# A change to a kernel

A Trainium2 kernel in raw Bass. Each change is traced through the code before it is run; then its result is given, and at the end why.

## The inputs

From the reference program:

~~~python
D_MODEL = 1024
BATCH = 1
SEQ = 1024
DEPTH = 1
GRID_W = 64
CTX_LEN = 256
HEAD_DIM = 64
W_SC = D_MODEL // 4
W_NA = D_MODEL // 2
NA_HEADS = W_NA // HEAD_DIM
W_CF = D_MODEL // 4
D_MIX = W_SC + W_NA + W_CF
SC_K = 3
CF_K = 31
NA_ROWS = 8
NA_COLS = 16
NORM_EPS = 1e-6
LN_EPS = 1e-5
PROJ_SIZES = [W_SC] * 4 + [W_NA] * 4 + [W_CF] * 3
PROJ_SPLITS = [int(s) for s in np.cumsum(PROJ_SIZES)[:-1]]
D_PROJ = int(sum(PROJ_SIZES))
_first_inputs = first_inputs
_narrow_inputs = first_inputs
A_HEADS = 4
A_HEAD_DIM = 64
A_WIDTH = A_HEADS * A_HEAD_DIM
IDX_HEADS = 4
IDX_DIM = 64
TOPK_MAX = 256
B_GROUPS = 4
B_WIDTH = 256
B_GROUP_DIM = B_WIDTH // B_GROUPS
CHUNK = 128
C_HEADS = 4
C_HEAD_DIM = 32
C_V_DIM = 2 * C_HEAD_DIM
C_WIDTH = C_HEADS * C_V_DIM
N_BRANCH = 3
D_FF = 4 * D_MODEL
Q_BLOCK = 128
EPS = 1e-6
NEG = -1e30
N_IN = sum(IN_SIZES)
_first_inputs_2 = second_inputs
_narrow_inputs_2 = second_inputs
BRANCH_WIDTH = 512
ATTN_HEADS = 8
ATTN_KV_HEADS = 2
WINDOW = 128
def setup_inputs(seed=0):
    out = dict(first_inputs(seed))
    for name, value in second_inputs(seed + 1).items():
        if name != "x":
            out[name + "_2"] = value
    for name, value in third_inputs(seed + 2).items():
        if name != "x":
            out[name + "_3"] = value
    return out
def setup_inputs(seed=0):
    import zlib
    import numpy as np
    out = dict(_drawn_inputs(seed))
    spreads = {}
    factors = {'ctx': 8.0, 'c_ctx': 8.0, 'diff_lambda_2': 26.744, 'attn_sinks_3': 6.074, 'ssd_D_3': 7.962}
    for name, (base, spread) in spreads.items():
        noise = np.random.default_rng([zlib.crc32(name.encode()), seed]).standard_normal(out[name].shape)
        drawn = base * np.exp(spread * noise) if base else spread * noise
        out[name] = __import__('jax').numpy.asarray(drawn.astype(out[name].dtype))
    for name, factor in factors.items():
        out[name] = (out[name] * factor).astype(out[name].dtype)
    return out
~~~

## The kernel

This version passes the check below. Parts that the changes do not touch are left out, as marked.

~~~python
from contextlib import ExitStack
from itertools import chain
import numpy as np
import concourse.bass as bass
from concourse import mybir
ALU = mybir.AluOpType
ACT = mybir.ActivationFunctionType
F32 = mybir.dt.float32
BF16 = mybir.dt.bfloat16
I32 = mybir.dt.int32
F32R = mybir.dt.float32r
AX = mybir.AxisListType.X
NEG = -1.0e30
D = 1024
S = 1024
NT = 8
KT = 8
class Lane:
# ... lines 19 to 21 left out
    def wait_ge(self, sem, value):
        if self.passed.get(sem.num, 0) < value:
            self.e.wait_ge(sem, value)
            self.passed[sem.num] = value
# ... lines 26 to 28 left out
    def all_of(self, events):
        for sem, value in events:
            self.wait_ge(sem, value)
# ... lines 32 to 41 left out
        u.full = self.prev = (u.bank.s_full, u.bank.fills)
# ... lines 43 to 53 left out
    def at(self, k):
        return self.sem, self.base + k
# ... lines 56 to 68 left out
        self.before, self.free = (bank.s_free, bank.uses - 1), (bank.s_free, bank.uses)
        self.full = None
# ... lines 71 to 74 left out
        self.banks, self.at = list(banks), 0
# ... lines 76 to 78 left out
        self.at = (i + 1) % len(self.banks)
# ... lines 80 to 82 left out
        self.slot, self.buf, self.w, self.src, self.there, self.before = slot, buf, view, src, there, before
# ... lines 84 to 86 left out
        self.src, self.kt, self.cols, self.slots = src.rearrange("(k p) c -> p k c", p=128), kt, cols, slots
        self.before = [b for i in slots for b in p.slast[i]]
        self.there = [p.expect(f"slot_{i}") for i in slots]
        use, free = p.closes + 2 * len(p.announced), max([b.closed for b in self.before])
        self.at = max(p.chunks[-1].at if p.chunks else 0, min(use, max(free + 1, use - 3)))
# ... lines 92 to 103 left out
        self.U, self.K = {}, {}
class Prog:
    def __init__(self, nc, ctx, a):
# ... lines 107 to 110 left out
        engines = {"T": nc.tensor, "V": nc.vector, "A": nc.scalar, "G": nc.gpsimd}
# ... lines 112 to 115 left out
        self.lanes = [{k: Lane(e, None if k == "T" else self.sem(f"{names[k]}_{strand}"), passed[k], chunks[k])
# ... lines 117 to 126 left out
    def expect(self, name):
        self.loads[name] = self.loads.get(name, 0) + 16
        return self.sem(name), self.loads[name]
    def ends(self):
        return [x.prev for lanes in self.lanes for x in lanes.values() if x.prev]
    def sb(self, ctx, shape, dt=F32):
        self.n += 1
        place = -(-self.nc.sbuf_base // 32) * 32
        buf = ctx.enter_context(self.nc.sbuf_tensor(f"t{self.n}", shape, dt))
        self.places[buf.name] = place
        return buf
    def rounded(self, buf, shape, skip=0, dt=F32R):
        self.n += 1
        return self.nc.alloc_sbuf_tensor_at(f"t{self.n}", shape, dt, offset=self.places[buf.name] + skip)
    def slot(self):
        order = [(self.wat + j) % len(self.wbuf) for j in range(len(self.wbuf))]
# ... lines 143 to 162 left out
        self.low, self.high = [self.rounded(self.wbuf[0], [128, 4, 1024], q) for q in (0, 16384)]
# ... lines 164 to 189 left out
    def sp_chunks(self, upto=None):
        while self.nloaded < min(len(self.chunks), len(self.chunks) if upto is None else upto):
            c = self.chunks[self.nloaded]
            for b in c.before:
                self.sp.wait_ge(*b.done)
            for q, i in enumerate(c.slots):
                n = c.cols // len(c.slots)
                dst = self.raw[:, i, 0:c.kt * n].rearrange("p (k c) -> p k c", k=c.kt)
                self.nc.sync.dma_start(dst, c.src[:, :, q * n:q * n + n]).then_inc(c.there[q][0], 16)
            self.nloaded += 1
# ... lines 200 to 219 left out
    p.xt = p.sb(ctx, [128, NT, D])
# ... lines 221 to 243 left out
def mm(T, out, pairs, start=True, stop=True):
# ... lines 245 to 274 left out
def run(steps):
    for _ in steps:
        pass
def rest(n):
    for _ in range(n):
        yield
def pe_section_T(p, s, T, name, src, cols, ready, hT=None, kt=KT, w=None):
# ... lines 282 to 299 left out
def pe_section_N(p, s, T, name, src, cols, ready, kt=KT, w=None):
# ... lines 301 to 315 left out
def pe_split_T(p, s, T, name, src, cols, ready, h=None):
# ... lines 317 to 336 left out
def pe_split_N(p, s, T, name, src, cols, ready, h=None):
# ... lines 338 to 359 left out
def act_splits(p, A):
    for c in due(p, A):
        n = c.size()
        for q, i in enumerate(c.slots):
# ... lines 364 to 366 left out
            A.e.activation(p.high[:, i, 0:n], p.raw[:, i, 0:n], ACT.Copy).then_inc(*A.give(p.s_whigh))
def pool_splits(p, G):
    for c in due(p, G):
        n = c.size()
        for q, i in enumerate(c.slots):
            G.wait_ge(*p.s_whigh.at(c.count - len(c.slots) + q + 1))
            G.e.tensor_tensor(p.low[:, i, 0:n], p.raw[:, i, 0:n], p.high[:, i, 0:n].bitcast(F32), ALU.subtract
# ... lines 374 to 377 left out
def on_split_T(p, s, name, cols, L, empty, splits=None):
    for c in range((cols + 127) // 128):
        for h in range(2):
            yield from rest(KT - 1)
# ... lines 382 to 385 left out
def on_split_N(p, s, name, L, empty, splits=None):
    for t in range(NT):
        yield from rest(KT // 2 - 1)
# ... lines 389 to 392 left out
def on_section_T(s, name, cols, empty):
    for c in range((cols + 127) // 128):
        for h in range(2):
            yield from rest(KT - 1)
            empty(c, h, s.U[name, c, h])
            yield
def on_section_N(s, name, empty):
    for t in range(NT):
        yield from rest(KT // 2 - 1)
        empty(t, s.U[name, t])
        yield
def nothing(*_):
# ... lines 405 to 407 left out
class Norm:
    def __init__(self, p, name, n, x, ready, junk, bufs, dest, g=None, last_g=None, loaded=(), wait=(), pair=False,
                 after=None, spilled=None):
        self.spilled = spilled
        self.n, self.x, self.ready, self.junk, self.bufs, self.dest = n, x, ready, junk, bufs, dest
        self.g, self.last_g, self.loaded, self.wait, self.pair = g, last_g, loaded, wait, pair
        self.after = after
        self.steps = 5 if last_g is not None else 3
        self.U, self.K = {}, {}
        of = "context" if after is not None else "norm"
        self.s_sq2, self.s_root2, self.s_scaled = [p.sig(f"{of}_{x}") for x in ("squares", "root", "scaled")]
        if last_g is not None:
            self.s_sq1, self.s_root1, self.s_x = p.sig("last_squares"), p.sig("last_root"), p.sig("last_scaled")
        if pair:
            self.s_high = p.sig("norm_high")
# ... lines 423 to 430 left out
def pe_norm(N, t, k, p, T):
    if k < N.steps - 1:
        return
    b = N.bufs[t % 2]
# ... lines 435 to 439 left out
def dve_norm(N, t, k, p, V):
# ... lines 441 to 445 left out
    if k == N.steps - 2:
        q, b = p.sm[:, 8 + t:9 + t], N.bufs[t % 2]
# ... lines 448 to 451 left out
        elif N.after is not None:
# ... lines 453 to 458 left out
    if k == N.steps - 1 and N.pair:
        for h in range(2):
            u = N.U[t, h]
            high, low = [d[:, h * 4:h * 4 + 4, t, :] for d in N.dest]
            if N.spilled:
                V.wait_ge(*N.spilled[t])
            V.wait_ge(*N.s_high.at(2 * t + h + 1))
            v.tensor_tensor(low, split(u.x[:, :], 128), high.bitcast(F32), ALU.subtract).then_inc(*V.free(u))
def act_norm(N, t, k, p, A):
# ... lines 468 to 481 left out
    if k == N.steps - 1:
        for h in range(2):
# ... lines 484 to 486 left out
            out = A.give(N.s_high) if N.pair else A.free(u)
# ... lines 488 to 501 left out
class Branches:
    def __init__(self, p, order, kt, cols, gate_src, weight_src, outs):
        self.order, self.kt, self.cols, self.gate_src, self.weight_src, self.outs = order, kt, cols, gate_src, weight_src, outs
        self.U = {}
        self.t_out = [p.expect(f"gate_out_{i % len(outs)}") for i in range(48)]
        self.s_high, self.s_rest, self.s_parts = p.sig("branch_high"), p.sig("first_branch_rest"), p.sig("branch_parts")
        self.pieces = [(ch, br, h, c) for ch in range(D // cols) for br in order for h in range(2)
# ... lines 509 to 520 stand in the diff
            if piece[1] != self.order[0]:
                n += 1
                self.added[i] = n
    def sum_split(self, p, mlow, mhigh):
        self.mlow, self.mhigh = mlow, mhigh
        self.s_mhigh, self.s_mparts = p.sig("sum_high"), p.sig("sum_parts")
        self.whole = [i for i, piece in enumerate(self.pieces) if piece[1] == self.order[2]]
    def of(self, x, i):
        ch, _, h, c = self.pieces[i]
# ... lines 530 to 538 left out
def rest_of_gates(gates):
    yield from rest(len(gates) * 2 * KT)
def act_gates(p, B, A, gates):
    for g in gates:
        def empty(c, h, u):
            i, n = 2 * g + h, len(B.outs)
            A.wait_ge(*u.full)
            if i >= n:
                A.wait_ge(*B.t_out[i - n])
            A.e.activation(B.outs[i % n], u.x[:, :], ACT.Copy).then_inc(*A.free(u))
            A.own()
            A.e.dma_start(p.gd[i], B.outs[i % n]).then_inc(B.t_out[i][0], 16)
        yield from on_split_T(p, B, ("gate", g), 128, A, empty, act_splits)
def act_high_parts(B, A, br, rows):
    for k in rows:
        A.e.activation(B.high[br][k], B.y[br][k], ACT.Copy).then_inc(*A.give(B.s_high))
    yield
def pool_gates(p, G, gates):
    for g in gates:
        for h in range(2):
# ... lines 559 to 568 stand in the diff
    def rows(i, w, ks):
# ... lines 570 to 576 stand in the diff
    for i, (ch, br, h, c) in enumerate(B.pieces):
        if (h, c) == (0, 0):
            w = p.chunk(B.weight_src(br, ch), B.kt, B.cols)
        if i == 0:
            T.wait_ge(*p.s_wlow.at(w.count))
            for j in range(4):
                B.U[j] = p.g.next()
                T.wait_ge(*B.U[j].before)
                rows(j, w, range(B.kt // 2))
        elif i >= 4:
# ... lines 587 to 589 left out
        rows(i, w, range(B.kt // 2 if i < 4 else 0, B.kt)).then_inc(*T.fill(B.U[i]))
# ... lines 591 to 595 left out
def dve_products(p, B, V, split_sum):
    v = V.e
    V.all_of(B.begin)
    def left(n, k):
        br = B.order[n]
        V.wait_ge(*B.s_high.at(n * B.kt + k + 1))
        v.tensor_tensor(B.low[br][k], B.y[br][k], B.high[br][k].bitcast(F32), ALU.subtract).then_inc(*V.give(B.s_parts))
    def sum_left(i):
        if split_sum and i in B.whole:
# ... lines 605 to 611 stand in the diff
        V.wait_ge(*u.full)
        V.wait_ge(*B.s_gate.at(i + 1))
        v.tensor_tensor(b if i in B.added else B.of(B.m, i), b, u.x[:, :], ALU.mult).then_inc(*V.free(u))
        if i < B.kt:
            left(2, i)
# ... lines 617 to 619 left out
def act_products(p, B, A, split_sum):
# ... lines 621 to 627 left out
    for i in range(48):
        b = B.bufs[i % len(B.bufs)]
        A.wait_ge(*B.t_in[i])
        a.activation(b, b, ACT.Sigmoid).then_inc(*A.give(B.s_gate))
        if i < B.kt:
            br = B.order[2]
            a.activation(B.high[br][i], B.y[br][i], ACT.Copy).then_inc(*A.give(B.s_high))
# ... lines 635 to 639 left out
def pool_products(p, B, G):
    G.all_of(B.begin)
    pool_splits(p, G)
    for i in range(48):
        if i in B.added:
            m = B.of(B.m, i)
            G.wait_ge(*B.U[i].free)
            G.e.tensor_tensor(m, m, B.bufs[i % len(B.bufs)], ALU.add).then_inc(*G.give(B.s_sum))
        if B.last_col(i):
            closed(p, G, pool_splits)
def sp_products(p, B, SP, beside):
    n, per = len(B.bufs), 2 * B.cols // 128
    for i, (ch, br, h, c) in enumerate(B.pieces):
        j = (B.order.index(br) * 8 + ch * (B.cols // 128) + c) * 2 + h
# ... lines 654 to 664 stand in the diff
            while upto < min(now + 4, len(p.chunks)) and not any(b in p.chunks[now + 1:] for b in p.chunks[upto].before):
                upto += 1
            p.sp_chunks(upto)
        beside(i)
    p.sp_chunks()
def pe_out(p, B, o, T, src, marks, after):
    n, first, four, all_parts = marks
    for ch in range(4):
        w = p.chunk(src[:, ch * 256:ch * 256 + 256], KT, 256)
        def rows(t, ks):
            ts = slice(t * 128, t * 128 + 128)
            for k in ks:
                ins = three(T, o.U[ch, t].x[:, 0:256], (B.mhigh[:, k, ts], B.mlow[:, k, ts]),
                            (w.row(p.high, k), w.row(p.low, k)), k == 0, k == KT - 1)
            return ins
        T.wait_ge(*p.s_wlow.at(w.count))
        if ch == 0:
            T.wait_ge(*B.s_mparts.at(first))
            for t in range(4):
                o.U[ch, t] = p.g.next()
                T.wait_ge(*o.U[ch, t].before)
                rows(t, range(n))
        for t in range(NT):
            ahead = ch == 0 and t < 4
            if not ahead:
# ... lines 690 to 692 left out
            rows(t, range(n if ahead else 0, KT)).then_inc(*T.fill(o.U[ch, t]))
# ... lines 694 to 702 left out
    off, at = {}, 0
# ... lines 704 to 709 left out
    at, m = p.off[name]
# ... lines 711 to 713 left out
def block1(p):
    with ExitStack() as c1:
        s = Stage()
        s.qT, s.kT = [p.sb(c1, [128, 4, S]) for _ in range(2)]
        s.vv, s.gg = [p.sb(c1, [128, NT, 512]) for _ in range(2)]
        s.aT, s.cT = [p.sb(c1, [128, 2, S]) for _ in range(2)]
# ... lines 720 to 737 left out
def modulate(p, s, c2):
    s.cs = p.sb(c2, [128, 16])
    s.ctx_in = s.vv[:, 0:4, :].rearrange("p (t a) b -> p t (a b)", t=2)
    s.rows = s.gg[0:2, 0:4, :].rearrange("p a b -> p (a b)")
    s.t_x = [p.expect(f"x{t}") for t in range(NT)]
    s.t_ctx = [p.expect(f"y{t}") for t in range(2)]
    s.t_gate = p.expect("z0")
    s.s_silu, s.s_csb, s.s_ab = p.sig("silu_c"), p.sig("c_over_columns"), p.sig("scale_and_shift")
    bufs = [s.t1024[:, q, :] for q in range(2)]
    s.N = Norm(p, "x", NT, p.xt, lambda t: [s.t_x[t]], s.junk, bufs, p.hT)
    s.Nc = Norm(p, "ctx", 2, s.ctx_in, lambda t: [s.t_ctx[t]], s.junk, bufs, s.hcT, after=s.N)
# ... lines 749 to 754 left out
def pe_modulate(p, s, T):
    T.wait_ge(*p.t_const)
    cs2 = s.cs[:, :].rearrange("p (w k) -> p k w", w=2)
    for i in range(8):
        s.N.round(i, pe_norm, p, T)
        w = p.weight(p.a["w_ada"][0, :, i * 256:i * 256 + 256], KT, 256)
        if i % 4 == 0:
            u = s.U["rows", i // 4] = p.s.next()
# ... lines 763 to 774 left out
    for q in range(2):
        T.wait_ge(*s.U["rows", q].free)
    for n in range(16):
        ins = T.e.transpose(u.x[:, 2 * n:2 * n + 2], s.rows[:, n * 128:n * 128 + 128], p.ident[0:2, 0:2])
    ins.then_inc(*T.fill(u))
def dve_modulate(p, s, V):
# ... lines 781 to 791 left out
    u = s.U["rows", 0]
    V.wait_ge(*u.full)
    v.tensor_copy(s.rows[:, 0:1024], u.x[0:2, :]).then_inc(*V.free(u))
# ... lines 795 to 811 left out
def act_modulate(p, s, A):
# ... lines 813 to 824 left out
    a.activation(s.rows[:, 1024:2048], u.x[0:2, :], ACT.Copy).then_inc(*A.free(u))
# ... lines 826 to 838 left out
def sp_modulate(p, s, SP):
    for t in range(NT):
        SP.e.dma_start(p.xt[:, t, :], p.a["x"][0, t * 128:t * 128 + 128, :]).then_inc(s.t_x[t][0], 16)
# ... lines 842 to 934 left out
def mix1(p, s, c2):
# ... lines 936 to 940 left out
    s.begin = p.ends()
# ... lines 942 to 945 left out
    first, second = p.lanes[0], p.lanes[1]
# ... lines 947 to 1260 left out
    def __init__(self, p, operands, wh, src, begin, t_x, gate=None):
        self.src, self.begin, self.t_x, self.gate = src, begin, t_x, gate
        self.operands = [(m, p.rounded(m, m.shape), hi) for m, hi in operands]
        self.pairs = [(hi[:, k, :], lo[:, k, :]) for m, lo, hi in self.operands for k in range(m.shape[1])]
        self.ahead = [p.weight(src[:, ch * 256:ch * 256 + 256], KT, 256) for ch in range(4)]
        self.lows = [p.rounded(w.buf, [128, KT, 256]) for w in self.ahead]
        self.highs = [*wh, wh[0], p.rounded(self.ahead[0].buf, [128, KT, 256])]
        self.U, self.K = {}, {}
# ... lines 1269 to 1290 left out
def dve_add_out(p, o, V, after):
    v = V.e
    def weight(ch):
        h, l = o.highs[ch][:, :, :], o.lows[ch][:, :, :]
        V.wait_ge(*o.s_whigh.at(ch + 1))
        v.tensor_tensor(l, o.ahead[ch].w, h.bitcast(F32), ALU.subtract).then_inc(*V.give(o.s_w))
# ... lines 1297 to 1334 left out
def act_add_out(p, o, A, after, beside=None):
    a = A.e
    def weight(ch):
        A.wait_ge(*o.ahead[ch].there)
        if ch >= 2:
            A.wait_ge(*o.U[0, NT - 1].full)
        a.activation(o.highs[ch][:, :, :], o.ahead[ch].w, ACT.Copy).then_inc(*A.give(o.s_whigh))
# ... lines 1342 to 1360 left out
def out1(p, s, c2):
# ... lines 1362 to 1364 left out
    s.begin = p.ends()
    s.t_g = [p.expect("z0"), p.expect("z1")]
    t_x = [p.expect(f"x{t}") for t in range(NT)]
    high = [p.rounded(s.gg, [128, 2, S]), p.rounded(s.vv, [128, 4, S]), p.rounded(s.gg, [128, 2, S], 8 * S)]
# ... lines 1369 to 1372 left out
    N = Norm(p, "x", NT, p.xt, lambda t: [o.K["x", t]], s.t1024[:, 0, :], [b0, b1], p.h, s.g2, s.fg, s.t_g, pair=True,
# ... lines 1374 to 1381 left out
    for src, kt, cols in first2(p):
# ... lines 1383 to 1396 left out
class Keys:
    def __init__(self, p, s):
        self.raw = p.rounded(s.t512b, [128, KT, 68], 0, F32)
        self.high, self.low = p.rounded(s.vc, [128, KT, 68]), p.rounded(s.kcT, [128, KT, 68])
        self.there, self.s_high, self.s_low = p.expect("y0"), p.sig("key_weights_high"), p.sig("key_weights_rest")
        self.rows, self.s_rows = s.t1024[0:68, 1, :], p.sig("key_rows")
        self.u, self.tiles = p.s.next(), p.s.next()
        self.half = []
        self.full = []
def pe_keys(p, ki, N, h, rows, T):
# ... lines 1407 to 1410 left out
    for k in rows:
        ins = three(T, split(ki.u.x[0:68, hs], 128), (ki.high[:, k, :], ki.low[:, k, :]),
# ... lines 1413 to 1416 left out
def pe_keys_turned(p, ki, h, T):
    T.wait_ge(*ki.tiles.before)
    T.wait_ge(*(ki.u.free if h else ki.s_rows.at(1)))
    for t in range(4 * h, 4 * h + 4):
        ins = T.e.transpose(ki.tiles.x[:, t * 128:t * 128 + 68], ki.rows[:, t * 128:t * 128 + 128], p.ident[0:68, 0:68])
    ins.then_inc(*T.fill(ki.tiles, h == 1))
    ki.full.append(ki.tiles.full)
def act_keys_out(ki, h, A):
    hs = slice(h * 512, h * 512 + 512)
    A.wait_ge(*ki.half[h])
    A.e.activation(ki.rows[:, hs], ki.u.x[0:68, hs], ACT.Copy).then_inc(*(A.free(ki.u) if h else A.give(ki.s_rows)))
def act_keys(ki, A):
    A.wait_ge(*ki.there)
    A.e.activation(ki.high[:, :, :], ki.raw[:, :, :], ACT.Copy).then_inc(*A.give(ki.s_high))
def pool_keys(ki, G):
    G.wait_ge(*ki.s_high.at(1))
    G.e.tensor_tensor(ki.low[:, :, :], ki.raw[:, :, :], ki.high[:, :, :].bitcast(F32), ALU.subtract
                      ).then_inc(*G.give(ki.s_low))
def sp_out1(p, s, ki, N, t_x, t_spill, SP):
# ... lines 1436 to 1441 left out
    for t in range(NT):
        SP.e.dma_start(p.xt[:, t, :], p.a["x"][0, t * 128:t * 128 + 128, :]).then_inc(t_x[t][0], 16)
    for t in range(NT):
        if t == NT - 1:
            p.sp_chunks()
        SP.wait_ge(*N.s_x.at(t + 1))
        SP.e.dma_start(p.xd[t * 128:t * 128 + 128, :], p.xt[:, t, :]).then_inc(t_spill[t][0], 16)
# ... lines 1449 to 1459 left out
def host_vec(inp):
    rows = []
    for v in V_CAT:
        n, c = v.split()
        rows.append(np.asarray(inp[n]).reshape(int(c), 128))
    return np.ascontiguousarray(np.concatenate(rows, 0).T)
def first2(p):
    return [(p.a["w_in_2"][0][:, c0:c0 + 128], KT, 128) for c0 in (768, 896)]
def block2(p, th):
    s = Stage()
    s.th, s.begin = th, p.ends()
    s.win = p.a["w_in_2"][0]
    s.wb = [p.a[f"w_branch_{n}_2"][0] for n in "abc"]
    with ExitStack() as c1:
        s.aqT, s.iqT, s.cqT, s.ckT = [p.sb(c1, [128, 2, S]) for _ in range(4)]
# ... lines 1475 to 1477 left out
    p.xt, p.hT = p.hT, p.xt
    p.hh, p.hl = p.rounded(p.hT, [128, KT, S]), p.sb(p.ctx, [128, KT, S], F32R)
    return mlp(p, s.B, s.t_x, p.ends())
def mix2(p, s, c2):
    s.cv, s.u, s.v = [p.sb(c2, [128, NT, 256]) for _ in range(3)]
    s.kiT, widest = [p.sb(c2, [128, S]) for _ in range(2)]
    s.ybT = p.sb(c2, [128, 2, S])
    s.av = s.v
    s.akT = s.u[:, :, :].rearrange("p t c -> p (t c)").rearrange("p (k s) -> p k s", k=2)
    s.rb = [p.sb(c2, [128, 512]) for _ in range(2)]
    select_buffers(p, s, c2, widest)
    s.P1 = [p.sb(c2, [128, S]) for _ in range(2)]
    P2 = p.sb(c2, [128, 2, S])
    s.P2 = [P2[:, q, :] for q in range(2)]
    s.gs = [p.sb(c2, [128, 512]) for _ in range(2)]
    s.pt = [p.sb(c2, [128, 4, 128]) for _ in range(3)]
# ... lines 1494 to 1497 left out
    s.s1, s.s2, s.rat, s.amx, s.asum = [p.sb(c2, [128, 8]) for _ in range(5)]
# ... lines 1499 to 1501 left out
    s.wsT, s.dl, s.sg_g, s.sg_b, s.gsub = [p.sb(c2, n) for n in ([128, 4, 128], [128, 128], [128, 256], [128, 256],
                                                                 [128, 64])]
    s.sqd = p.sb(c2, [128, 256])
    s.kn = s.P1[0][:, :].rearrange("p (t c) -> p t c", c=128)
    s.t_c = [p.expect(f"y{i}") for i in range(6)]
    s.parts, s.pt_done, s.p1_done = {}, [], []
    B = s.B = Branches(p, (1, 2, 0), 2, 512, lambda br, n: s.win[:, 2372 + br * D + n * 128:2500 + br * D + n * 128],
# ... lines 1509 to 1515 stand in the diff
    s.s_vroot, s.s_vnormed, s.s_sgu = p.sig("gate_roots"), p.sig("gate_normed"), p.sig("gated_units")
    one, two, three_ = p.lanes
    pe_mix2(p, s, one["T"], two["T"], three_["T"])
    for br in (1, 2):
        p.announce(B.weight_src(br, 0), 2, 512)
    dve_mix2(p, s, one["V"], two["V"], three_["V"])
    act_mix2(p, s, one["A"], two["A"], three_["A"])
    pool_mix2(p, s, one["G"], two["G"], three_["G"])
    sp_mix2(p, s, p.sp)
# ... lines 1525 to 1531 stand in the diff
    for ch in range(2):
        p.announce(p.a["w_out_2"][0][:, ch * 256:ch * 256 + 256], KT, 256)
    dve_products(p, B, one["V"], True)
    act_products(p, B, one["A"], True)
# ... lines 1536 to 1543 left out
def pe_turn_weights(p, s, T, key, P, nblk):
    s.parts[key] = []
    for g in range(0, nblk, 4):
# ... lines 1547 to 1550 left out
        s.parts[key].append((len(s.pt_done), m, u))
        s.pt_done.append(None)
    s.p1_done.append(u.full)
def act_turned(s, A, key):
    for i, m, u in s.parts[key]:
# ... lines 1556 to 1559 left out
def pe_times_values(p, s, T, key, po, out, values, last):
    g, n = 0, len(s.parts[key])
    for j, (i, m, u) in enumerate(s.parts[key]):
# ... lines 1563 to 1573 left out
def pe_mix2(p, s, T, Td, Tf):
    T.all_of(s.begin)
    th, win, flags = s.th, s.win, set()
# ... lines 1577 to 1581 left out
    for g in range(2):
        u = s.U["kt", g] = p.g.next()
        T.wait_ge(*u.before)
        T.wait_ge(*s.s_knormed.at(NT))
        turn(p, T, u, [s.kn[:, g * 4 + b, :] for b in range(4)]).then_inc(*T.fill(u))
# ... lines 1587 to 1593 stand in the diff
def until(flags, *names):
    while not flags.issuperset(names):
        yield
def selected(flags, n):
    if n % 4 == 0 and n >= 8:
        yield from until(flags, ("index", n // 4))
def picking(batch, flags):
    yield from rest(2 + 31 * len(batch))
    for i in batch:
        yield from rest(2)
# ... lines 1604 to 1608 left out
def pe_index2(p, s, T, flags):
    T.wait_ge(*s.U["iq", 1, 1].free)
    T.wait_ge(*s.U["kt", 1].free)
    for batch in BATCHES:
        for i, k0, m, h in index_units(batch):
# ... lines 1614 to 1616 left out
            mm(T, u.x[:, 0:m], [(s.iqT[hp:hp + 64, h // 2, i * 128:i * 128 + 128], s.kiT[hp:hp + 64, k0:k0 + m])]
# ... lines 1618 to 1620 left out
def pe_diff_scores(p, s, T, n):
    i, h = n // 4, n % 4
    for c in range(2):
# ... lines 1624 to 1626 left out
        pe_scores(T, u, s.cqT[b:b + 32, h // 2, i * 128:i * 128 + 128], s.ckT[b:b + 32, h // 2, :], (i + 1) * 128)
def pe_diff2(p, s, T):
    for c in range(2):
        T.wait_ge(*s.U["cq", c, 1].free)
        T.wait_ge(*s.U["ck", c, 1].free)
    for t in (NT - 2, NT - 1):
        T.wait_ge(*s.U["cv", t].free)
    pe_diff_scores(p, s, T, 0)
    yield
    for n in range(4 * NT):
        i, h = n // 4, n % 4
        yield
        T.wait_ge(*s.s_p.at(n + 1))
        pe_turn_weights(p, s, T, ("diff", n), s.P1[n % 2], i + 1)
        yield
        if n + 1 < 4 * NT:
            pe_diff_scores(p, s, T, n + 1)
            yield
        if h == 0:
            po = s.U["diff_o", i] = p.po.take()
            T.wait_ge(*po.before)
        pe_times_values(p, s, T, ("diff", n), po, po.x[:, h * 64:h * 64 + 64],
                        lambda b: s.cv[:, b, h * 64:h * 64 + 64], h == 3)
        yield
        if h < 3:
            continue
        yield
        yield
        u = s.U["diff_out", i] = p.g.next()
        T.wait_ge(*u.before)
        T.wait_ge(*s.s_out.at(i + 1))
        turn(p, T, u, [s.osb[:, b * 128:b * 128 + 128] for b in range(2)]).then_inc(*T.fill(u))
        if i < NT - 1:
            yield
    yield
def pe_filler2(p, s, T, flags):
    th, win = s.th, s.win
    yield from pe_split_N(p, s, T, "sv", win[:, 1348:1604], 256, th)
    yield from both(rest(NT), pe_split_N(p, s, T, "su", win[:, 1092:1348], 256, th), 4.0)
    T.wait_ge(*s.s_ws.at(1))
    for t in range(NT):
        u = s.U["sgu", t] = p.g.next()
        T.wait_ge(*u.before)
        T.wait_ge(*s.s_vnormed.at(t + 1))
        for g in range(4):
            ins = mm(T, u.x[:, g * 64:g * 64 + 64], [(s.wsT[:, g, :], s.v[:, t, g * 64:g * 64 + 64])])
# ... lines 1673 to 1680 left out
    yield from pe_split_N(p, s, T, "av", win[:, 512:768], 256, th)
    flags.add("av")
def pe_attend_scores(p, s, T, n):
    i, h = n // 4, n % 4
    b = (h % 2) * 64
    u = s.U["attend", n] = p.s.next()
    T.wait_ge(*u.before)
    pe_scores(T, u, s.aqT[b:b + 64, h // 2, i * 128:i * 128 + 128], s.akT[b:b + 64, h // 2, :], (i + 1) * 128)
def pe_attend2(p, s, T, flags):
    T.wait_ge(*s.U["av", NT - 1].free)
    pe_attend_scores(p, s, T, 0)
    pe_attend_scores(p, s, T, 1)
    yield
    for n in range(4 * NT):
        i, h = n // 4, n % 4
        T.wait_ge(*s.U["attend", n].free)
        pe_turn_weights(p, s, T, ("attend", n), s.P1[n % 2], i + 1)
        yield
        if n + 2 < 4 * NT:
            yield from selected(flags, n + 2)
            pe_attend_scores(p, s, T, n + 2)
            yield
        if h == 0:
            po = s.U["attend_o", i] = p.po.take()
            T.wait_ge(*po.before)
        pe_times_values(p, s, T, ("attend", n), po, po.x[:, h * 64:h * 64 + 64],
                        lambda b: s.av[:, b, h * 64:h * 64 + 64], h == 3)
        yield
        if h < 3:
            continue
        yield
        u = s.U["attend_out", i] = p.g.next()
        T.wait_ge(*u.before)
        T.wait_ge(*s.U["attend_o", i].free)
        turn(p, T, u, [s.osb[:, b * 128:b * 128 + 128] for b in range(2)]).then_inc(*T.fill(u))
        yield
def dve_mix2(p, s, V, Vd, Vf):
# ... lines 1718 to 1750 left out
    for name, dst in (("cq", s.cqT), ("ck", s.ckT)):
# ... lines 1752 to 1755 left out
                v.tensor_scalar(half(dst, c, 0), u.x[:, :], 32.0 ** -0.5, None, ALU.mult).then_inc(*V.free(u))
            else:
                v.tensor_copy(half(dst, c, 0), u.x[:, :]).then_inc(*V.free(u))
    for t in range(0, NT, 2):
        u = s.U["cv", t]
# ... lines 1761 to 1767 stand in the diff
    q = s.q = Stage()
    s.sc = {i: p.sb(c2, [128, (i + 1) * 128]) if i < 7 else widest for i in range(2, NT)}
    s.notsel = {i: p.rounded(s.sc[i - 1], [128, (i + 1) * 128], 0, BF16) for i in range(3, NT)}
    s.notsel[2] = p.sb(c2, [128, 3 * 128], BF16)
    q.unread = [[p.rounded(s.sc[7], [128, S], skip, BF16) for skip in (0, 2048)],
                [p.rounded(b, [128, S], 0, BF16) for b in s.rb]]
    q.ties = [(s.sc[6][:, :], s.sc[5][:, :]), (s.kiT[:, :], s.iqT[:, 0, :])]
    q.written = []
    small = p.sb(c2, [128, 60])
    q.least, q.span, q.count, q.sign, q.T, q.need = [small[:, a:a + 6] for a in range(0, 36, 6)]
# ... lines 1778 to 1789 left out
def dve_index2(p, s, V, flags):
# ... lines 1791 to 1793 left out
    for x, batch in enumerate(BATCHES):
        for i, k0, m, h in index_units(batch):
            sc, r, wt = s.sc[i][:, k0:k0 + m], s.rb[n % 2][:, 0:m], s.iw[:, i, h:h + 1]
# ... lines 1797 to 1811 left out
def dve_count(s, V, x, i, than, op):
    q = s.q
    k = len(q.written)
    if k >= 2:
        V.wait_ge(*q.written[k - 2])
    V.e.tensor_scalar(q.unread[x][k % 2][:, 0:(i + 1) * 128], s.sc[i][:, :], than, 0.0, op, ALU.add,
                      accum_out=q.count[:, i - 2:i - 1]).then_inc(*V.step())
    q.written.append(V.prev)
# ... lines 1820 to 1863 left out
        T, need, (tie, rank) = q.T[:, c:c + 1], q.need[:, c:c + 1], [b[:, 0:nk] for b in q.ties[x]]
# ... lines 1865 to 1893 left out
def dve_diff2(p, s, V):
    v = V.e
    dve_diff_scores(p, s, V, 0)
    yield
    for n in range(4 * NT):
        i, h = n // 4, n % 4
        nk = (i + 1) * 128
        r, p1, p2 = s.rat[:, n % 4:n % 4 + 1], s.P1[n % 2], s.P2[n % 2]
        V.wait_ge(*s.U["diff", n, 1].free)
        v.reciprocal(r, s.s2[:, n % 8:n % 8 + 1]).then_inc(*V.step())
        V.own()
        v.tensor_scalar(r, r, s.s1[:, n % 8:n % 8 + 1], s.lam[:, 0:1], ALU.mult, ALU.mult).then_inc(*V.step())
        V.own()
        v.scalar_tensor_tensor(p1[:, 0:nk], p2[:, 0:nk], r, p1[:, 0:nk], ALU.mult, ALU.add).then_inc(*V.give(s.s_p))
        s.K["diff_p", n] = V.prev
        yield
        yield
        if n + 1 < 4 * NT:
            dve_diff_scores(p, s, V, n + 1)
            yield
        yield
        if h < 3:
            continue
        u, o3 = s.U["diff_o", i], split(s.osb[:, :], 64)
        v.reciprocal(s.rinv, s.s1[:, 4 * (i % 2):4 * (i % 2) + 4]).then_inc(*V.step())
        V.own()
        V.wait_ge(*u.full)
        if i:
            V.wait_ge(*s.U["diff_out", i - 1].full)
        v.tensor_tensor(o3, split(u.x[:, 0:256], 64), bc_heads(s.rinv, 64), ALU.mult).then_inc(*V.free(u))
        V.own()
        v.tensor_tensor(s.sqd[:, :], s.osb[:, :], s.osb[:, :], ALU.mult).then_inc(*V.step())
        V.own()
        v.tensor_reduce(s.rms4, split(s.sqd[:, :], 64), AX, ALU.add).then_inc(*V.step())
        s.K["squares", i] = V.prev
        yield
        V.wait_ge(*s.s_sq.at(i + 1))
        v.tensor_tensor(o3, o3, bc_heads(s.rms4, 64), ALU.mult).then_inc(*V.step())
        V.own()
        v.tensor_tensor(o3, o3, bc_over(s.gsub[:, :], 4), ALU.mult).then_inc(*V.give(s.s_out))
        yield
        if i < NT - 1:
            yield
    yield
def dve_filler2(p, s, V, flags):
# ... lines 1939 to 1957 left out
    for t in range(NT):
        u = s.U["sgu", t]
# ... lines 1960 to 1968 left out
    yield from on_split_N(p, s, "av", V, nothing)
    flags.add("av")
def dve_attend_scores(p, s, V, n):
    v, i, x = V.e, n // 4, s.U["attend", n].x
    nk = (i + 1) * 128
    V.wait_ge(*s.U["attend", n].full)
# ... lines 1975 to 1982 left out
def dve_attend2(p, s, V, flags):
    v = V.e
    dve_attend_scores(p, s, V, 0)
    dve_attend_scores(p, s, V, 1)
    yield
    for n in range(4 * NT):
        i, h = n // 4, n % 4
        yield
        if n + 2 < 4 * NT:
            yield from selected(flags, n + 2)
            dve_attend_scores(p, s, V, n + 2)
            yield
        yield
        if h < 3:
            continue
        u = s.U["attend_o", i]
        V.wait_ge(*s.U["attend", n].free)
        v.reciprocal(s.rinv, s.asum[:, 4 * (i % 2):4 * (i % 2) + 4]).then_inc(*V.step())
        V.own()
        V.wait_ge(*u.full)
        V.wait_ge(*(s.U["attend_out", i - 1] if i else s.U["diff_out", NT - 1]).full)
        v.tensor_tensor(split(s.osb[:, :], 64), split(u.x[:, 0:256], 64), bc_heads(s.rinv, 64), ALU.mult
                        ).then_inc(*V.free(u))
        yield
        yield
def act_mix2(p, s, A, Ad, Af):
# ... lines 2009 to 2012 left out
    for c in range(2):
        for h in range(2):
            u = s.U["iq", c, h]
            A.wait_ge(*u.full)
            a.activation(half(s.iqT, c, h), u.x[:, :], ACT.Copy, scale=0.125).then_inc(*A.free(u))
# ... lines 2018 to 2023 left out
    for name, dst in (("cq", s.cqT), ("ck", s.ckT)):
# ... lines 2025 to 2031 left out
    for t in range(1, NT, 2):
        u = s.U["cv", t]
        A.wait_ge(*u.full)
        a.activation(s.cv[:, t, :], u.x[:, 0:256], ACT.Copy).then_inc(*A.free(u))
# ... lines 2036 to 2046 stand in the diff
        for i, k0, m, h in index_units(batch):
            u = s.U["index", i, k0, h]
            A.wait_ge(*u.full)
            if n >= 2:
                A.wait_ge(*s.K["score", n - 2])
            A.e.activation(s.rb[n % 2][:, 0:m], u.x[:, 0:m], ACT.Relu).then_inc(*A.free(u))
# ... lines 2053 to 2055 left out
def act_diff_scores(p, s, A, n):
    nk = (n // 4 + 1) * 128
    for c in range(2):
# ... lines 2059 to 2063 left out
        A.e.activation((s.P2 if c else s.P1)[n % 2][:, 0:nk], u.x[:, 0:nk], ACT.Exp, bias=m,
                       accum_out=(s.s2 if c else s.s1)[:, n % 8:n % 8 + 1]).then_inc(*A.free(u))
def act_diff2(p, s, A):
    act_diff_scores(p, s, A, 0)
    yield
    for n in range(4 * NT):
        i, h = n // 4, n % 4
        yield
        act_turned(s, A, ("diff", n))
        yield
        if n + 1 < 4 * NT:
            act_diff_scores(p, s, A, n + 1)
            yield
        yield
        if h < 3:
            continue
        yield
        yield
        u = s.U["diff_out", i]
        A.wait_ge(*u.full)
        A.e.activation(s.cqT[:, :, i * 128:i * 128 + 128], split(u.x[:, 0:256], 128), ACT.Copy).then_inc(*A.free(u))
        if i < NT - 1:
            yield
    yield
def act_filler2(p, s, A, flags):
# ... lines 2089 to 2095 left out
    yield from both(rest(NT), on_split_N(p, s, "su", A, gelu(s.u), act_splits), 4.0)
# ... lines 2097 to 2108 left out
    def values(t, u):
        A.wait_ge(*u.full)
        a.activation(s.av[:, t, :], u.x[:, 0:256], ACT.Copy).then_inc(*A.free(u))
    yield from on_split_N(p, s, "av", A, values, act_splits)
    flags.add("av")
def act_attend_scores(p, s, A, n):
    nk, u = (n // 4 + 1) * 128, s.U["attend", n]
# ... lines 2116 to 2119 left out
def act_attend2(p, s, A, flags):
    act_attend_scores(p, s, A, 0)
    act_attend_scores(p, s, A, 1)
    yield
    for n in range(4 * NT):
        i, h = n // 4, n % 4
        act_turned(s, A, ("attend", n))
        yield
        if n + 2 < 4 * NT:
            yield from selected(flags, n + 2)
            act_attend_scores(p, s, A, n + 2)
            yield
        yield
        if h < 3:
            continue
        yield
        u = s.U["attend_out", i]
        A.wait_ge(*u.full)
        A.e.activation(s.aqT[:, :, i * 128:i * 128 + 128], split(u.x[:, 0:256], 128), ACT.Copy).then_inc(*A.free(u))
        yield
def pool_mix2(p, s, G, Gd, Gf):
    G.all_of(s.begin)
    G.all_of(s.t_c)
    G.e.affine_select(out=s.wsT[:, :, :], in_=s.wsT[:, :, :], compare_op=ALU.is_ge, fill=0.0, base=0,
# ... lines 2144 to 2149 left out
    flags = set()
    def index():
        for batch in BATCHES:
            yield from rest(len(index_units(batch)))
            yield from picking(batch, flags)
    def attend():
        yield
        for n in range(4 * NT):
            yield
            if n + 2 < 4 * NT:
                yield from selected(flags, n + 2)
                yield
            yield
# ... lines 2163 to 2172 stand in the diff
        i, h = n // 4, n % 4
        yield
        yield
        if n + 1 < 4 * NT:
            yield
        yield
        if h < 3:
            continue
        G.wait_ge(*s.K["squares", i])
        pool_root(p, G, s.rms4, s.rms4, 64.0, 1e-6).then_inc(*G.give(s.s_sq))
        yield
        yield
        if i < NT - 1:
            yield
    yield
def pool_filler2(p, s, G, flags):
# ... lines 2189 to 2199 left out
    yield from rest(NT)
    yield from on_split_T(p, s, "aq", 256, G, nothing, pool_splits)
    yield from on_split_T(p, s, "ak", 256, G, nothing, pool_splits)
    yield from on_split_N(p, s, "av", G, nothing, pool_splits)
    flags.add("av")
def sp_mix2(p, s, SP):
    SP.all_of(s.begin)
    a = p.a
    for dst, src, t in ((s.wsT[:, :, :], a["sgu_wT"].rearrange("g s t -> s g t"), s.t_c[0]),
# ... lines 2209 to 2214 left out
    p.sp_chunks()
def mlp(p, B, t_x, begin):
    with ExitStack() as c1:
        s = Stage()
        s.hh, s.hl = p.sb(c1, [128, 8, S], F32R), p.hl
        s.ah, s.al = [p.sb(c1, [128, 4, S], F32R) for _ in range(2)]
        s.parts = [[p.sb(c1, [128, 1024], F32R)[:, :] for _ in range(2)] for _ in range(3)]
        s.parts.append([s.hh[:, 5, :], s.hh[:, 6, :]])
        s.tmp = [B.m[:, 0, 0:512], B.m[:, 0, 512:1024]]
        s.s_high, s.s_split, s.s_act = p.sig("mlp_weight_high"), p.sig("mlp_weight_parts"), p.sig("mlp_act_parts")
        s.s_first = p.sig("mlp_first_parts")
        g, junk, b0, b1 = [p.rounded(s.ah, [128, 4, D], 0, F32)[:, q, :] for q in range(4)]
        o, one = Stage(), p.lanes[0]
        t_g = p.expect("z0")
        N = Norm(p, "mlp", NT, p.xt, lambda t: [o.K["x", t]], junk, [b0, b1], (tiled(s.hh), tiled(s.hl)), g,
                 loaded=[t_g], wait=begin, pair=True)
        T = one["T"]
# ... lines 2232 to 2239 left out
        N.finish(pe_norm, p, T, beside=lambda i: pe_first_up(p, s, N, T, 0, range(4 * i, 4 * i + 4)))
# ... lines 2241 to 2244 left out
        p.sp_chunks()
# ... lines 2246 to 2248 left out
        s.th, s.begin = [N.U[NT - 1, 1].free], p.ends()
        s.t_g = [p.expect("z0"), p.expect("z1")]
        s.rows = [p.rounded(s.hh, [128, 8, S], 0, F32)[:, q, :] for q in range(5)]
        s.t_spill = [p.expect("z2") for _ in range(NT)]
        s.used = {}
        p.use_slots()
        for src, kt, cols in first3(p):
            p.announce(src, kt, cols)
        s.N = Norm(p, "last", NT, p.xt, lambda t: [s.K["x", t]], s.rows[2], s.rows[3:5], (tiled(p.hh), tiled(p.hl)), s.rows[1],
                   s.rows[0], s.t_g, [], pair=True)
# ... lines 2259 to 2265 left out
def dve_out2(p, o, N, t_x, V):
    for ch in range(4):
        for t in range(NT):
            u, x = o.U[ch, t], p.xt[:, t, ch * 256:ch * 256 + 256]
# ... lines 2270 to 2287 left out
def pool_out2(p, s, N, begin, G):
# ... lines 2289 to 2292 left out
    for t in range(NT):
        N.round(t, pool_norm, p, G)
        if t in (4, 5):
            hi, lo = mlp_part(s, t - 4)
            w = s.chunks[0][0]
            G.wait_ge(*s.s_high.at(t - 3))
# ... lines 2299 to 2304 left out
def act_split(s, A, i):
    w, kt = s.chunks[i // 2]
# ... lines 2307 to 2310 left out
    A.e.activation(mlp_part(s, i)[0], w.w[:, :, (i % 2) * n:(i % 2) * n + n], ACT.Copy).then_inc(*A.give(s.s_high))
# ... lines 2312 to 2329 left out
    kt = s.chunks[j // 2][1]
    hi, lo = s.parts[3 if j == 63 else j % 3]
    return split(hi, 1024 // kt), split(lo, 1024 // kt)
def pe_mlp(p, s, T):
    T.all_of(s.begin)
    for f in range(8):
# ... lines 2336 to 2350 left out
        order = [(t, c) for t in range(NT) for c in range(4)] if f == 7 else [(t, c) for c in range(4) for t in range(NT)]
# ... lines 2352 to 2358 left out
    s.N.finish(pe_norm, p, T, beside=lambda t: pe_early(p, s.N, t, T))
# ... lines 2360 to 2375 left out
        (src, kt, cols) = first3(p)[0]
# ... lines 2377 to 2392 left out
def dve_mlp(p, s, V):
    v = V.e
    V.all_of(s.begin)
    def splits(j):
        for i in mlp_splits(j):
# ... lines 2398 to 2400 left out
            V.wait_ge(*s.s_high.at(i + 1))
# ... lines 2402 to 2456 left out
def pool_mlp(p, s, G):
    G.all_of(s.begin)
    n = 0
    for f in range(8):
        for c, h in ups(f):
            G.wait_ge(*s.K["high", n])
# ... lines 2463 to 2469 left out
def sp_mlp(p, s, SP):
    p.sp_weights()
    SP.wait_ge(*s.U["up", 7, 3, 1].full)
    SP.e.dma_start(s.rows[0], p.a["final_norm_g_2"].partition_broadcast(128)).then_inc(s.t_g[0][0], 16)
    SP.e.dma_start(s.rows[1], p.a["norm_g_3"][0].partition_broadcast(128)).then_inc(s.t_g[1][0], 16)
    p.sp_chunks()
    for t in range(NT):
        SP.wait_ge(*s.N.s_x.at(t + 1))
        SP.e.dma_start(p.xd[t * 128:t * 128 + 128, :], p.xt[:, t, :]).then_inc(s.t_spill[t][0], 16)
# ... lines 2479 to 2487 left out
        self.place, self.at = place, 0
# ... lines 2489 to 2500 left out
        s.th, s.begin = th, p.ends()
# ... lines 2502 to 2504 left out
        s.yA, s.yC, s.gs = take(4, S), take(4, S), [take(512) for _ in range(4)]
        s.room, s.rest = room, room[:, take.at:22784]
        s.xflat = p.xt[:, :, :].rearrange("p t c -> p (t c)")
        p.h = (tiled(p.hh), tiled(p.hl))
        B = s.B = Branches(p, (2, 0, 1), 4, 256, lambda br, n: s.win[:, 4376 + br * D + n * 128:4504 + br * D + n * 128],
                           lambda br, ch: s.wb[br][:, ch * 256:ch * 256 + 256], s.gs)
# ... lines 2511 to 2527 left out
        s.begin = p.ends()
# ... lines 2529 to 2542 left out
        s.begin = p.ends()
# ... lines 2544 to 2555 left out
        s.begin = p.ends()
        run(both(pe_gla(p, s.g, s, one["T"]), pe_gates(p, B, two["T"], GATES[2], th), Q3))
        for br in (2, 0):
# ... lines 2559 to 2572 left out
    B, one = s.B, p.lanes[0]
# ... lines 2574 to 2638 left out
        for i, _ in enumerate(steps):
# ... lines 2640 to 2653 left out
def pe_window(p, w, s, T):
# ... lines 2655 to 2659 left out
    for n in range(2 * NT):
# ... lines 2661 to 2666 left out
        parts = w.parts[n] = []
# ... lines 2668 to 2848 left out
def act_window_prepare(p, w, s, A):
# ... lines 2850 to 2853 left out
    def out_of_bank(g):
# ... lines 2855 to 2860 left out
        if name == "wk":
            a.activation(w.av[:, t, :], u.x[:, 128:256], ACT.Copy).then_inc(*A.step())
# ... lines 2863 to 2978 left out
    w.kT, w.av = take(2, S), take(NT, 128)
# ... lines 2980 to 2990 left out
    w.parts, w.pt_done, w.pb_done = {}, [], []
# ... lines 2992 to 3048 left out
    return (i for i, _ in enumerate(steps))
# ... lines 3050 to 3418 left out
    g.at = [take(4, 128) for _ in range(2)]
# ... lines 3420 to 3436 left out
def pe_gla_prepare(p, g, s, T):
# ... lines 3438 to 3440 left out
    for cc in range(2):
        for h in range(2):
# ... lines 3443 to 3445 left out
            for q in range(2):
                T.wait_ge(*g.U["low", 0, q].free)
# ... lines 3448 to 3555 left out
    for _ in range(8):
# ... lines 3557 to 3580 left out
    for _ in range(18):
        closed(p, G, pool_splits)
    yield
def pe_gla(p, g, s, T):
    T.all_of(s.begin)
    def first(t):
# ... lines 3587 to 3628 left out
def dve_gla(p, g, s, V):
    v, keep = V.e, g.msk[:, :].bitcast(I32)
    V.all_of(s.begin)
    def first(t):
# ... lines 3633 to 3742 left out
~~~

## The check

Each version is built for the chip and then run in the instruction-level simulator with its race detector on. The run must end, and the outputs must be finite and agree with the reference within bounds. A version can fail by a data race, a semaphore race, a deadlock, NaN or inf, wrong values, a read of memory that it has not written, or a refusal by the build. The simulator fills memory that was never written with NaN and refuses most reads of bytes that still belong to an earlier tile.

## Change 1, to the kernel above

~~~diff
--- before.py
+++ after.py
@@ -509,12 +509,15 @@
                        for c in range(cols // 128)]
     def gate(self, g):
         return self.gate_src(self.order[g // 8], g % 8)
-    def parts(self, y, low, high):
-        self.y, self.low, self.high = y, low, high
-    def sum(self, p, m, bufs):
-        self.m, self.bufs = m, bufs
+    def parts(self, y, low, high, ahead=1):
+        self.y, self.low, self.high, self.ahead = y, low, high, ahead
+    def rest_there(self, n, k):
+        return self.s_rest.at(n * self.kt + k + 1) if n < self.ahead else self.s_parts.at((n - self.ahead) * self.kt + k + 1)
+    def sum(self, p, m, bufs, more=()):
+        self.m, self.bufs = m, [b for b, _ in more] + bufs
+        self.free = [events for _, events in more] + [[self.t_out[48 - len(bufs) + q]] for q in range(len(bufs))]
         self.begin, self.first = p.ends(), len(p.chunks) - len(p.announced)
-        self.t_in = [p.expect(f"gate_in_{i % len(bufs)}") for i in range(48)]
+        self.t_in = [p.expect(f"gate_in_{i % len(self.bufs)}") for i in range(48)]
         self.s_gate, self.s_sum = p.sig("gate"), p.sig("branch_added")
         self.added, n = {}, 0
         for i, piece in enumerate(self.pieces):
@@ -559,10 +562,10 @@
             yield from rest(KT - 1)
             closed(p, G, pool_splits)
             yield
-def pool_first_rest(B, G, rows):
-    br = B.order[0]
+def pool_first_rest(B, G, rows, n=0):
+    br = B.order[n]
     for k in rows:
-        G.wait_ge(*B.s_high.at(k + 1))
+        G.wait_ge(*B.s_high.at(n * B.kt + k + 1))
         G.e.tensor_tensor(B.low[br][k], B.y[br][k], B.high[br][k].bitcast(F32), ALU.subtract).then_inc(*G.give(B.s_rest))
     yield
 def pe_products(p, B, T):
@@ -570,7 +573,7 @@
         ch, br, h, c = B.pieces[i]
         n, hs, u = B.order.index(br), slice(h * 512, h * 512 + 512), B.U[i]
         for k in ks:
-            T.wait_ge(*(B.s_parts.at((n - 1) * B.kt + k + 1) if n else B.s_rest.at(k + 1)))
+            T.wait_ge(*B.rest_there(n, k))
             ins = three(T, u.x[:, :], (w.block(p.high, k, c), w.block(p.low, k, c)),
                         (B.high[br][k][:, hs], B.low[br][k][:, hs]), k == 0, k == B.kt - 1)
         return ins
@@ -605,7 +608,7 @@
             V.wait_ge(*B.s_mhigh.at(B.whole.index(i) + 1))
             v.tensor_tensor(B.of(B.mlow, i), B.of(B.m, i), B.of(B.mhigh, i).bitcast(F32), ALU.subtract
                             ).then_inc(*V.give(B.s_mparts))
-    for k in range(B.kt):
+    for k in range(B.kt if B.ahead == 1 else 0):
         left(1, k)
     for i, (ch, br, h, c) in enumerate(B.pieces):
         u, b = B.U[i], B.bufs[i % len(B.bufs)]
@@ -654,11 +657,11 @@
         SP.wait_ge(*B.t_out[j])
         if i >= n:
             SP.wait_ge(*(B.s_sum.at(B.added[i - n]) if i - n in B.added else B.U[i - n].free))
-        elif i < len(B.outs):
-            SP.wait_ge(*B.t_out[48 - len(B.outs) + i])
         else:
-            SP.all_of(B.begin)
+            SP.all_of(B.free[i])
         SP.e.dma_start(B.bufs[i % n], p.gd[j]).then_inc(B.t_in[i][0], 16)
+        if i == 2:
+            p.sp_chunks(B.first + 4)
         if i % per == per - 1:
             now = B.first + i // per
             upto = p.nloaded
@@ -1509,7 +1512,7 @@
                        lambda br, ch: s.wb[br][:, ch * 512:ch * 512 + 512], [b[:, :] for b in s.gs])
     B.parts(*([[y[:, k, :] for k in range(2)] for y in ys] for ys in (
         (s.aqT, s.ybT, s.cqT), [p.rounded(y, [128, 2, S]) for y in (s.aqT, s.ybT, s.cqT)],
-        [p.rounded(y, [128, 2, S]) for y in (s.iqT, P2, s.ckT)])))
+        [p.rounded(y, [128, 2, S]) for y in (s.iqT, P2, s.ckT)])), ahead=2)
     s.s_ws, s.s_lam = p.sig("sgu_weights_masked"), p.sig("lambda_exp")
     s.s_kroot, s.s_knormed = p.sig("key_roots"), p.sig("keys_normed")
     s.s_p, s.s_sq, s.s_out = p.sig("difference"), p.sig("root_of_squares"), p.sig("attention_out")
@@ -1525,7 +1528,8 @@
 def finish_branches2(p, s):
     B, one = s.B, p.lanes[0]
     p.g = Ring([*p.pg, p.po])
-    B.sum(p, p.xt, [b[:, :] for b in s.gs + s.rb])
+    B.sum(p, p.xt, [b[:, :] for b in s.gs], [(b[:, :], s.q.written[-2:]) for b in s.rb]
+          + [(s.wsT[:, :, :].rearrange("p a b -> p (a b)"), [s.U["sgu", NT - 1].full])])
     B.sum_split(p, p.rounded(p.xt, [128, KT, S]), p.rounded(s.cv, [128, KT, S]))
     s.t_x = [p.expect(f"x{t}") for t in range(NT)]
     pe_products(p, B, one["T"])
@@ -1587,7 +1591,7 @@
     run(pe_split_T(p, s, T, "cq", win[:, 1604:1860], 256, th))
     run(pe_split_T(p, s, T, "ck", win[:, 1860:2116], 256, th))
     run(pe_split_N(p, s, T, "cv", win[:, 2116:2372], 256, th))
-    attention = chain(pe_diff2(p, s, Td), until(flags, "av"), pe_attend2(p, s, Td, flags))
+    attention = chain(pe_diff2(p, s, Td), until(flags, "av"), rest(4), pe_attend2(p, s, Td, flags))
     beside = chain(pe_filler2(p, s, Tf, flags), pe_gates(p, s.B, Tf, range(24), th))
     run(both(pe_index2(p, s, T, flags), both(attention, beside, R2), R1))
 R1, R2 = 1.75, 2.0
@@ -1761,7 +1765,7 @@
         V.wait_ge(*u.full)
         v.tensor_copy(s.cv[:, t, :], u.x[:, 0:256]).then_inc(*V.free(u))
     flags = set()
-    attention = chain(dve_diff2(p, s, Vd), until(flags, "av"), dve_attend2(p, s, Vd, flags))
+    attention = chain(dve_diff2(p, s, Vd), until(flags, "av"), rest(4), dve_attend2(p, s, Vd, flags))
     beside = chain(dve_filler2(p, s, Vf, flags), rest_of_gates(range(24)))
     run(both(dve_index2(p, s, V, flags), both(attention, beside, R2), R1))
 def select_buffers(p, s, c2, widest):
@@ -2036,11 +2040,11 @@
         if t % 4 == 3:
             closed(p, A, act_splits)
     flags = set()
-    attention = chain(act_diff2(p, s, Ad), until(flags, "av"), act_attend2(p, s, Ad, flags))
+    attention = chain(act_diff2(p, s, Ad), until(flags, "av"), act_high_parts(s.B, Ad, 1, range(1)),
+                      act_high_parts(s.B, Ad, 1, range(1, 2)), act_high_parts(s.B, Ad, 2, range(1)),
+                      act_high_parts(s.B, Ad, 2, range(1, 2)), act_attend2(p, s, Ad, flags))
     beside = chain(act_filler2(p, s, Af, flags), act_gates(p, s.B, Af, range(24)))
     run(both(act_index2(p, s, A, flags), both(attention, beside, R2), R1))
-    for br in (1, 2):
-        run(act_high_parts(s.B, A, br, range(2)))
 def act_index2(p, s, A, flags):
     n = 0
     for batch in BATCHES:
@@ -2163,10 +2167,11 @@
             if n % 4 == 3:
                 yield
                 yield
-    attention = chain(pool_diff2(p, s, Gd), until(flags, "av"), attend())
+    attention = chain(pool_diff2(p, s, Gd), until(flags, "av"), pool_first_rest(s.B, Gd, range(1)),
+                      pool_first_rest(s.B, Gd, range(1, 2)), pool_first_rest(s.B, Gd, range(1), 1),
+                      pool_first_rest(s.B, Gd, range(1, 2), 1), attend())
     beside = chain(pool_filler2(p, s, Gf, flags), pool_gates(p, Gf, range(24)))
     run(both(index(), both(attention, beside, R2), R1))
-    run(pool_first_rest(s.B, G, range(2)))
 def pool_diff2(p, s, G):
     yield
     for n in range(4 * NT):
~~~

### Trace

1. The hunks in order.
- `Branches.parts` gains `ahead`. `rest_there` picks `s_rest` or `s_parts`. `sum` puts the `more` buffers in front, builds `self.free`, and counts `gate_in` modulo the longer list.
- `pool_first_rest` takes a branch number `n`, and `pe_products` waits through `rest_there`.
- `dve_products` skips `left(1, k)` when `ahead` is 2.
- `sp_products` waits on `B.free[i]` and calls `p.sp_chunks(B.first + 4)` at i = 2.
- Block 2 sets `ahead=2`. Its buffers become rb0, rb1, wsT, gs0, gs1.
- T and V get `rest(4)`. ACT gets four `act_high_parts` and Pool four `pool_first_rest` between the two attentions, and the tail runs disappear.

2. Semaphore numbers, with order (1, 2, 0) and kt 2. ACT gives `s_high` for ybT k0, k1 (1, 2), then cqT k0, k1 (3, 4). `act_products` gives aqT at i = 0, 1 (5, 6). Pool waits `n * B.kt + k + 1`: 1, 2 for n = 0 and 3, 4 for n = 1, and gives `s_rest` 1 to 4. PE waits `s_rest` 1, 2 and 3, 4, then `s_parts.at((2 - 2) * 2 + k + 1)` = 1, 2. V gives `s_parts` only from `left(2, i)`, i = 0, 1, after `s_high` 5, 6. All values are met, and each semaphore has one incrementing engine. With `ahead=1`, `rest_there(1, k)` gives `s_parts.at(k + 1)`, the old number.

3. Are the steps still aligned over the engines? Each `act_high_parts` and `pool_first_rest` yields once, so four yields stand against `rest(4)` on T and V. Pool's wait for `s_high` k stands at the step where ACT issues it. ACT's instruction has no wait of its own, so it depends only on earlier ACT waits. No cycle appears from this.

4. What do the moved writes overwrite? High of branch 1 is P2, of branch 2 ckT; the lows go in place into ybT and cqT. The last readers are V's `scalar_tensor_tensor` at n = 31 (P2) and PE's scores at n = 31 (ckT, cqT). ACT has already passed `A.wait_ge(*u.full)` for `diff_out` 7. PE filled that after `s.s_out.at(8)`, which V gives after its n = 31 work, and PE's own score reads come earlier in its order. That closes the write-after-read side. The body of the attend scores is left out; printed attend lines use P1, not P2.

5. Are the sources complete? ybT belongs to the filler's gated units, before the aq, ak and av sections. Its writer lines are left out. ACT empties eight `av` units afterwards, and PE takes a bank only after its previous user freed it, so for a ring of a few banks the earlier frees are covered.

6. cqT is closer. ACT writes `s.cqT[:, :, i * 128:i * 128 + 128]` for i = 7 and then yields once. It issues high(1, k0), yield, high(1, k1), yield, and high(2, k0), which reads tile 7. No explicit `own()` stands between. The Trainium skill's VectorE page reports that a dependent same-engine read can be stale with nothing between, and that one intervening op removes the staleness on VectorE. It names a ScalarE accumulator case too, but gives no ordering for this one. Here two 1024-element ACT instructions intervene.

7. Is a wait also interleaved there? `both(attention, beside, R2)` with R2 = 2 appears to give about two filler steps per attention step, thus about six in the gap. `act_gates` acts once in eight steps, and its `A.own()` waits for an ACT instruction after the cqT write whenever it falls in the gap. The phase depends on left-out lines, `both` included. The old position, after all of `attend`, had ample waits. This is an open exposure, not a shown failure.

8. SP's buffers, n = 5. i = 0, 1: rb0, rb1 wait `s.q.written[-2:]`. Those are the last two `dve_count` events of the second batch, whose `q.unread[1]` is rb. Relu writes and score reads of rb precede them in the index work. i = 2: wsT [128, 4, 128] viewed as 512 floats waits for `sgu` 7 full, the last matmul reading wsT; the mask write precedes through `s_ws`. i = 3, 4: `t_out[46]`, `t_out[47]`, and `B.outs[46 % 2]` is gs0, so the mapping is right. i = 5 reuses rb0 and waits `B.U[0].free`, as piece 0 is not added. i = 47 uses buffer 2 and waits on piece 42's `s_sum`. V, ACT and Pool all index `len(B.bufs)`.

9. Does mhigh reach wsT? It starts at cv with 32 KiB: cv, u, v take 24 KiB, kiT and widest 8 KiB, ending exactly before ybT. wsT and rb lie beyond. All `more` buffers are 2 KiB fp32 and legal for DMA, ACT, V and Pool.

10. Block 3's call of `sum` is left out. With its four `outs`, `t_out[44 + q]` fits `44 % 4 = 0` if the list passed is `s.gs`; a longer list would name wrong events. The printed lines do not show one.

11. The early chunk load. Block 2 chunks hold 2 * 512 = 1024 elements, one slot each, and the low and high views show four slots. Chunks first to first + 3 thus follow gate chunks, whose freeing does not need a product. At i = 7 `upto` already equals first + 4, so that call is empty. At i = 15 the usual rule resumes. In block 3, 4 * 256 is 1024 too, with i = 2 before the first `per` boundary at 3. No wait on a product piece arises.

12. `left(1, k)` vanished together with its `s_parts` consumers. The removed tail runs were lane one's last events, but `p.ends()` collects `prev` of every lane, so the final attention and gate events remain in `B.begin`. One added semaphore, `gate_in_4`, is the only resource growth.

13. Weighing: counts, buffers and slots agree. The riskiest new access is ACT's read of cqT tile 7 (step 6), separated by two ACT instructions and probably a gate's `A.own()`; a race report there ranks first among failures. The unseen block 3 call comes second. For P2 and ckT the closing line is `A.wait_ge(*u.full)` on `diff_out` 7. The forecast is a pass.

Verdict before the run: it passes the check (chance of passing: 72 in 100).

### Result

The version passed the check. It also gave the right result on a Trainium2 chip.

## Why change 1 passed

A near version failed with a semaphore race:

~~~text
SemaphoreRace: Activation (I-12985) waits for semaphore $190 gate_in_0 >= 16, which can be met by SP (I-13221) (incremented it to 16) and also by SP (I-13225) (incremented it to 32): on hardware the wait may pass after either.
~~~

From that version to this one:

~~~diff
--- before.py
+++ after.py
@@ -518,5 +518,5 @@
         self.free = [events for _, events in more] + [[self.t_out[48 - len(bufs) + q]] for q in range(len(bufs))]
         self.begin, self.first = p.ends(), len(p.chunks) - len(p.announced)
-        self.t_in = [p.expect(f"gate_in_{i % len(bufs)}") for i in range(48)]
+        self.t_in = [p.expect(f"gate_in_{i % len(self.bufs)}") for i in range(48)]
         self.s_gate, self.s_sum = p.sig("gate"), p.sig("branch_added")
         self.added, n = {}, 0
~~~

The easiest place to break was the semaphore under each gate load. Block 2 now has five buffers, and `self.t_in = [p.expect(f"gate_in_{i % len(self.bufs)}") for i in range(48)]` gives each its own. The first five loads therefore use different semaphores. Load 5 returns to `gate_in_0`, but SP first waits for `B.U[0].free`. V gives that after `B.s_gate.at(1)`, and ACT gives that only after passing `A.wait_ge(*B.t_in[0])`. For an added piece SP waits on `s_sum`, which follows the same chain.

The near version counted modulo `len(bufs)`, the two `s.gs` buffers. Loads 0 and 2 then both used `gate_in_0`, expecting 16 and 32, while `SP.all_of(B.free[2])` never waits for ACT. The message says ACT's wait for 16 can be met by either SP load; the pair is likely loads 0 and 2 of block 2. On the chip load 2's engine increments could fill load 0's count, so ACT could read a partly landed buffer (not run).

The deciding rule is that a wait for a load's count must not be one that another load in flight on the same semaphore can also meet, as the message says; one semaphore per in-flight slot, the advice of the Trainium skill's DMA page, keeps to it here. The moved high parts hold too: `A.wait_ge(*u.full)` on `diff_out` 7 follows `s.s_out.at(8)`, hence V's last read of P2.

The trace in hindsight. Step 8 came nearest: it gives the buffer order, the `B.U[0].free` wait before load 5 and piece 42 before load 47, all correct on recount. It orders the buffers only; no step asks whether two loads in flight share a semaphore, though step 1 lists the `gate_in` count. So the main risk was passed without being closed.

Steps 5, 6 and 7 rested on left-out lines (the writers of ybT, `own`, `both`), step 10 on block 3's unseen call of `sum`, and step 8 on the unprinted `BATCHES`. The check's pass settles these doubts for the checker. The chip's right result shows no harm in that run, but not that step 6's same-engine read is ordered on every schedule.

To carry over. When a change lengthens a ring of DMA buffers, check that the semaphores are counted modulo the same new length, and that a semaphore's next load waits for something given after the consumer passed its previous wait, or after the previous load's increments all arrived.
